# A change to a kernel

A Trainium2 kernel in Tile. Each change is traced through the code before it is run; then its result is given, and at the end why.

## The inputs

From the reference program:

~~~python
D_MODEL = 1024
BATCH = 1
SEQ = 256
DEPTH = 2
CTX_LEN = 256
GRID_W = 64
MLA_HEADS = 8
QK_NOPE_DIM = 64
QK_ROPE_DIM = 32
QK_HEAD_DIM = QK_NOPE_DIM + QK_ROPE_DIM
V_HEAD_DIM = 64
Q_LORA_RANK = 256
KV_LORA_RANK = 128
MLA_OUT = MLA_HEADS * V_HEAD_DIM
CONV_DIM = 512
CONV_K = 3
IN_SPLITS = [Q_LORA_RANK,
             Q_LORA_RANK + KV_LORA_RANK,
             Q_LORA_RANK + KV_LORA_RANK + QK_ROPE_DIM,
             Q_LORA_RANK + KV_LORA_RANK + QK_ROPE_DIM + CONV_DIM,
             Q_LORA_RANK + KV_LORA_RANK + QK_ROPE_DIM + 2 * CONV_DIM]
D_IN = Q_LORA_RANK + KV_LORA_RANK + QK_ROPE_DIM + 3 * CONV_DIM
KV_COL_START = Q_LORA_RANK
KV_COL_END = Q_LORA_RANK + KV_LORA_RANK + QK_ROPE_DIM
MIX_WIDTH = MLA_OUT + CONV_DIM
D_FF = 2816
N_MOD = 9
ROPE_BASE = 10000.0
EPS = 1e-6
Q_BLOCK = 128
ATTN_SCALE = 1.0 / math.sqrt(QK_HEAD_DIM)
DEPTH_2 = 1
D_MIX = D_MODEL
ML_HEADS = 4
ML_HEAD_DIM = 128
ML_WIDTH = ML_HEADS * ML_HEAD_DIM
HG_HEADS = 4
CONV_W = 3
def setup_inputs(seed=0):
    out = dict(first_inputs(seed))
    for name, value in second_inputs(seed + 1).items():
        if name != "x":
            out[name + "_2"] = value
    return out
def setup_inputs(seed=0):
    import zlib
    import numpy as np
    out = dict(_drawn_inputs(seed))
    spreads = {}
    factors = {'ctx': 3.245,
     'b_ada': 3.037,
     'q_norm_w': 8.0,
     'kv_norm_w': 8.0,
     'norm1_w_2': 2.976,
     'mlstm_norm_w_2': 14.704,
     'hgrn_lb_logits_2': 8.0,
     'hgrn_norm_w_2': 3.113,
     'norm2_w_2': 6.541}
    for name, (base, spread) in spreads.items():
        noise = np.random.default_rng([zlib.crc32(name.encode()), seed]).standard_normal(out[name].shape)
        drawn = base * np.exp(spread * noise) if base else spread * noise
        out[name] = __import__('jax').numpy.asarray(drawn.astype(out[name].dtype))
    for name, factor in factors.items():
        out[name] = (out[name] * factor).astype(out[name].dtype)
    return out
~~~

## The kernel

This version passes the check below. Parts that the changes do not touch are left out, as marked.

~~~python
import math
from collections import deque
from contextlib import ExitStack
import numpy as np
import concourse.bass as bass
import concourse.tile as tile
from concourse import mybir
F32 = mybir.dt.float32
F32R = mybir.dt.float32r
I32 = mybir.dt.int32
U8 = mybir.dt.uint8
AF = mybir.ActivationFunctionType
# ... lines 13 to 15 left out
P = 128
T = 256
D = 1024
KD = 8
FF = 2816
NF = 22
# ... lines 22 to 25 left out
CHUNKS = [(0, 6), (6, 12), (12, 18), (18, 22)]
CTX = slice(0, T)
LAT = slice(T, 2 * T)
ALL = slice(0, 2 * T)
BOTH = [(CTX, 0), (LAT, 1)]
# ... lines 31 to 36 stand in the diff
    def __init__(self):
        self.cols, self.at, self.n = [], {}, 0
    def add(self, name, a):
        a = np.ascontiguousarray(a, np.float32)
        assert a.shape[0] == P
        self.at[name] = (self.n, a.shape[1])
        self.cols.append(a)
        self.n += a.shape[1]
    def array(self):
        return np.concatenate(self.cols, axis=1)
def _ktiles(w):
    K, M = w.shape
# ... lines 49 to 57 stand in the diff
    ar = (t // 64).astype(np.float32)[None, :] * inv[:, None]
    ac = (t % 64).astype(np.float32)[None, :] * inv[:, None]
    cos = np.concatenate([np.cos(ar), np.cos(ar), np.cos(ac), np.cos(ac)], axis=0)
    sin = np.concatenate([-np.sin(ar), np.sin(ar), -np.sin(ac), np.sin(ac)], axis=0)
    return cos.astype(np.float32), sin.astype(np.float32)
_SWAP = np.concatenate([np.arange(8, 16), np.arange(0, 8), np.arange(24, 32), np.arange(16, 24)])
def _layout(a):
    a = {k: np.asarray(v) for k, v in a.items()}
    out = {}
    out["xT"] = np.ascontiguousarray(
        np.concatenate([a["ctx"][0], a["x"][0]], axis=0).T.reshape(KD, P, 2 * T))
    out["c2T"] = np.ascontiguousarray(a["ctx_2"][0].T.reshape(KD, P, T))
    pk = _Pack()
    out["cc"] = np.concatenate([np.stack([_fm(a["c_ctx"]), _fm(a["c"][0])], axis=2).reshape(P, 16),
                                np.stack([_fm(a["c_ctx_2"]), _fm(a["c_2"][0])], axis=2).reshape(P, 16)], axis=1)
    pk.add("ident", np.eye(P, dtype=np.float32))
    pk.add("norm_w", _fm(a["norm_w"]))
    pk.add("b_ada", _fm(a["b_ada"]))
# ... lines 76 to 81 left out
    rope = np.zeros((P, T), np.float32)
# ... lines 83 to 85 left out
    pk.add("b_mod", _fm(a["b_mod_2"]))
    pk.add("norm1_w", _fm(a["norm1_w_2"]))
    pk.add("norm2_w", _fm(a["norm2_w_2"]))
    pk.add("final2_w", _fm(a["final_norm_w_2"]))
    gb = a["mlstm_gate_b_2"][0].reshape(4, 4)
    pk.add("gate_b", np.concatenate([np.tile(gb[i], 8) for i in (0, 2, 1, 3)])[:, None])
    pk.add("mconv", _fm(a["mlstm_conv_w_2"]))
    pk.add("mnorm", _fm(a["mlstm_norm_w_2"]))
    pk.add("hnorm", _fm(a["hgrn_norm_w_2"]))
    pk.add("fconv", _fm(a["ffn_conv_w_2"]))
    s, t = np.arange(P)[:, None], np.arange(P)[None, :]
    pk.add("tri", np.concatenate([np.where(s > t, BIG, 0.0), np.where(s < t, BIG, 0.0)], axis=1))
    out["pk"] = pk.array()
# ... lines 99 to 105 stand in the diff
            out[f"wfo{n}{i}"] = _ktiles(a[f"w_ffn{n}_out"][i])
        w = a["w_in"][i]
        kpe = w[:, 384:416]
        w = np.concatenate([w[:, 256:384], kpe, kpe, kpe, kpe[:, _SWAP], w[:, :256], w[:, 416:]], axis=1)
        out[f"win{i}"] = _ktiles(w)
        u = a["w_uq"][i].reshape(256, 8, 96)
        u = np.concatenate([u, u[:, :, 64:][:, :, _SWAP]], axis=2).reshape(256, 1024)
        out[f"wuq{i}"] = np.ascontiguousarray(u.reshape(2, P, 2, 4, P).transpose(2, 1, 3, 0, 4))
        kv = a["w_ukv"][i].reshape(128, 8, 128)
        out[f"wukv{i}"] = np.ascontiguousarray(
            np.concatenate([kv[:, :, :64].reshape(128, 512), kv[:, :, 64:].reshape(128, 512)], axis=1))
# ... lines 117 to 123 stand in the diff
    h = w[:, 2064:]
    out["w2"] = _ktiles(np.concatenate(
        [g, h[:, :512], h[:, 512:1536], w[:, 512:1024], w[:, :512], w[:, 1536:2048], h[:, 2048:]], axis=1))
    out["w2v"] = np.stack([_moving(h[:, 1536:2048]), _moving(w[:, 1024:1536])])
    out["wo2"] = _ktiles(a["w_out_2"][0])
    w = a["w_up_2"][0]
    out["wup"] = np.stack([_ktiles(w[:, :FF]), _ktiles(w[:, FF:])], axis=1)
    out["wdn"] = _ktiles(a["w_down_2"][0])
    return out, pk.at
class Trunk:
    def __init__(self, ctx, tc, aps, at):
        self.tc, self.nc, self.a, self.at = tc, tc.nc, aps, at
        pool = lambda name, bufs, **k: ctx.enter_context(tc.tile_pool(name=name, bufs=bufs, **k))
        self.cp = pool("cp", 1)
        self.xp = pool("xp", 8)
        self.ap = pool("ap", 21)
        self.wr = pool("wr", 5)
        self.ws = pool("ws", 4)
        self.tmp = pool("tmp", 8)
# ... lines 143 to 149 stand in the diff
        self.ones = self.cp.tile([P, T], F32, name="ones")
# ... lines 151 to 157 stand in the diff
        nc.sync.dma_start(out=self.pk[:, :n], in_=self.a["pk"][:, :n])
        self.ident = self.col("ident", 0, P)
        return lambda: nc.sync.dma_start(out=self.pk[:, n:], in_=self.a["pk"][:, n:])
    def col(self, name, i=0, n=1):
        o, _ = self.at[name]
        return self.pk[:, o + i:o + i + n]
    def ps(self, tag="B"):
        return self.pp.tile([P, 512], F32, tag=tag, name="ps", bufs={"A": 4, "B": 2, "O": 1}[tag])
    def next_ps(self):
        self.turn += 1
        return "OAB"[self.turn % 3]
    def slot(self, shape, dt=F32, name="a", tag="a"):
        return self.ap.tile([P] + list(shape), dt, tag=tag, name=name, **({"bufs": 4} if tag == "e" else {}))
    def pair(self, tag="a"):
        return self.slot([2, 512], F32R, "pr", tag)
    def tb(self, n=512, name="tb"):
        return self.tmp.tile([P, n], F32, tag="t", name=name)
    def ub(self, name="ub"):
        return self.tmp.tile([P, 512], F32, tag="u", name=name, bufs=2)
    def sm(self, n, name="sm"):
        return self.small.tile([P, n], F32, tag="s", name=name)
    def acc(self):
        return self.accp.tile([P, 512], F32, tag="acc", name="acc")
    def raw(self, src, shape, tag="wr"):
        t = (self.wr if tag == "wr" else self.ap).tile([P] + list(shape), F32, tag=tag, name="wr")
        self.nc.sync.dma_start(out=t, in_=src)
        return t
    def weight(self, src, a, b, pool=False):
        return self.split_w(self.raw(src, [a, b]), a, b, pool)
    def split_w(self, raw, a, b, pool=False, tag="ws"):
        nc = self.nc
        w = (self.ws if tag == "ws" else self.ap).tile([P, 2, a, b], F32R, tag=tag, name="ws")
        nc.scalar.copy(w[:, 0], raw)
        (nc.gpsimd if pool else nc.vector).tensor_tensor(out=w[:, 1], in0=raw, in1=w[:, 0], op=ALU.subtract)
# ... lines 192 to 197 left out
        mm(ps, sh, mh, start=start, stop=False)
        mm(ps, sh, ml, start=False, stop=False)
        mm(ps, sl, mh, start=False, stop=stop)
    def proj(self, h, w, sl, tag="B", hsl=None):
        ps = self.ps(tag)
# ... lines 203 to 207 left out
    def proj_n(self, h, ws, sls, tags):
        pss = [self.ps(t) for t in tags]
        n = len(h)
        for sl in sls:
            for k0, k1 in ((0, n - 5), (n - 5, n)):
                order = [(k, i) for k in range(k0, k1) for i in range(len(ws))]
                for k, i in order if k0 == 0 else sorted(order, key=lambda o: o[1]):
# ... lines 215 to 217 left out
        return pss
    def silu_c(self, name):
        nc = self.nc
        c32 = self.cp.tile([P, 2 * KD + 30], F32, name="c32_" + name)
        nc.vector.memset(c32, 0.0)
# ... lines 223 to 233 stand in the diff
            ps = box["ps"]
            for k, wt in zip((k0, k0 + 1), wts):
                for j in range(4):
                    nc.tensor.matmul(ps[32 * j:32 * j + 32], c32[:, 2 * k:2 * k + 32], wt[:, j, :],
                                     start=k == 0, stop=k == KD - 1)
            if k0 < KD - 2:
                return
# ... lines 241 to 249 stand in the diff
        while self.done < n and self.queue:
            self.done += 1
            load, piece = self.queue.popleft()
            piece(self.loaded.popleft() if self.loaded else load("wr"))
# ... lines 254 to 290 stand in the diff
            nc.scalar.activation(acc[:, sl], src[:, sl], AF.Square, scale=w)
        else:
            sq = self.tb(512, "sq")
            nc.scalar.activation(sq[:, sl], src[:, sl], AF.Square, scale=w)
            (nc.gpsimd if pool else nc.vector).tensor_tensor(out=acc[:, sl], in0=acc[:, sl], in1=sq[:, sl],
                                                             op=ALU.add)
    def rsqrt_small(self, ms, n):
# ... lines 298 to 303 left out
        for _ in range(3):
# ... lines 305 to 308 left out
    def rsmall(self, acc, n, sl):
        nc = self.nc
        c0, c1 = sl.start // P, sl.stop // P
        nt = c1 - c0
        ps = self.ps("A")
        for c in range(c0, c1):
            nc.tensor.matmul(ps[:, c - c0:c - c0 + 1], acc[:, c * P:c * P + P], self.ones[:, 0:1],
# ... lines 316 to 319 left out
    def spread(self, r, nt, sl):
        nc = self.nc
        dg = self.tb(512, "dg")
        nc.vector.tensor_tensor(out=dg[:, :nt * P].rearrange("p (c t) -> p c t", t=P),
                                in0=self.ident.unsqueeze(1).to_broadcast([P, nt, P]),
                                in1=r.unsqueeze(2).to_broadcast([P, nt, P]), op=ALU.mult)
        pr = self.ps("A")
        nc.tensor.matmul(pr[:, sl], self.ones[:, 0:P], dg[:, :nt * P], start=True, stop=True)
        return pr
    def rstat(self, acc, n, sl):
        return self.spread(self.rsmall(acc, n, sl), (sl.stop - sl.start) // P, sl)
    def modulate(self, h, x, r, A, sh, k, sl, s):
# ... lines 332 to 335 left out
        nc.scalar.activation(h[k][:, 0, sl], t[:, sl], AF.Identity, bias=sh[:, k, s:s + 1])
        nc.vector.scalar_tensor_tensor(out=h[k][:, 1, sl], in0=t[:, sl], scalar=sh[:, k, s:s + 1],
                                       in1=h[k][:, 0, sl], op0=ALU.add, op1=ALU.subtract)
    def norms(self, x, A, sh, streams, each=None, bg=0, pre=None):
        acc = self.acc()
        if len(streams) > 1:
            self.ahead(bg)
        h, todo = [], []
        for i, (sl, s) in enumerate(streams):
            for m in range(KD):
                if each:
                    each(m, sl, s)
                self.sumsq(acc, x[m], sl, m == 0, pool=len(streams) > 1)
                if pre and i == len(streams) - 1 and m == 3:
                    self.pre = [self.weight(src, KD, P) for src in pre]
                    self.ahead(bg)
                if todo:
                    h.append(self.pair())
                    todo.pop(0)()
            r = self.rstat(acc, D, sl)
            todo = [lambda k=k, r=r, sl=sl, s=s: self.modulate(h, x, r, A, sh, k, sl, s) for k in range(KD)]
            if i == len(streams) - 1:
                self.bg(bg)
        for f in todo:
            if len(h) < KD:
                h.append(self.pair())
            f()
        return h
    def residual(self, ps, x, gate, m, streams):
        for sl, s in streams:
            self.nc.vector.scalar_tensor_tensor(out=x[m][:, sl], in0=ps[:, sl], scalar=gate[:, m, s:s + 1],
                                                in1=x[m][:, sl], op0=ALU.mult, op1=ALU.add)
    def down_group(self, src, k0, nk, m0, nm, pool=False):
        return self.split_w(self.raw_group(src, k0, nk, m0, nm), nm * nk, P, pool)
    def raw_group(self, src, k0, nk, m0, nm):
        raw = self.wr.tile([P, nm * nk, P], F32, tag="wr", name="wr")
        self.nc.sync.dma_start(out=raw.rearrange("p (m k) c -> p m k c", k=nk),
                               in_=src[m0:m0 + nm, :, k0:k0 + nk, :].rearrange("m p k c -> p m k c"))
        return raw
    def down(self, x, acts, w, j, m, sl, gate, streams, tag=None, hsl=None):
        ps = self.proj(acts, w[:, :, j:j + len(acts), :], sl, tag or self.next_ps(), hsl)
        self.residual(ps, x, gate, m, streams)
    def tail(self, x, acts, src, k0, gate, hsl=None, pool=False):
        nk = len(acts)
        nm = KD // nk
        ws = []
        for g in range(nk):
            if 2 * g < nk:
                w = self.down_group(src, k0, nk, nm * g, nm, pool)
                ws += [w[:, :, nk * i:nk * i + nk] for i in range(nm)]
            else:
                raw = self.raw_group(src, k0, nk, nm * g, nm)
                for i in range(0, nm, 4 // nk):
                    w = self.split_w(raw[:, nk * i:nk * i + 4], 4, P, pool, "a")
# ... lines 390 to 396 stand in the diff
                n = ups(f)
                up(f, acts[f - c0:f - c0 + n])
# ... lines 399 to 415 stand in the diff
            n = len(out)
            ws = self.pre if f == 0 else [self.weight(wi[f, u], KD, P) for u in range(2)]
            if f == 0 and self.begun:
                pss, self.begun = self.begun, None
                for ps, w in zip(pss, ws):
                    for k in range(4, KD):
                        self.mm3(ps, w[:, 0, k, :], w[:, 1, k, :], h[k][:, 0], h[k][:, 1], False, k == KD - 1)
            else:
                pss = self.proj_n(h, ws, [s[0] for s in streams] if f == 0 else [sl],
                                  ["A", "A", "B", "B"] if n == 2 else ["AAB"[f % 3]] * 2)
            for i, a in enumerate(out):
                sg = self.tb(512, "sg")
                nc.scalar.activation(sg[:, sl], pss[2 * i][:, sl], AF.Silu)
                nc.vector.tensor_tensor(out=sg[:, sl], in0=sg[:, sl], in1=pss[2 * i + 1][:, sl], op=ALU.mult)
                self.split(sg[:, sl], a, sl)
        return self.ffn(x, sl, lambda f: 2 if f == 0 else 1, up, wo, gate, streams, bg)
    def small_norm(self, src, n, nw, sl):
        nc = self.nc
        acc = self.acc()
        for i, s in enumerate(src):
            self.sumsq(acc, s, sl, i == 0)
        r = self.rstat(acc, n, sl)
        out = []
        for i, s in enumerate(src):
# ... lines 440 to 444 left out
            out.append(pr)
        return out
    def rope(self, ps, out):
        nc = self.nc
        rp = self.col("rope", 0, T)
        t = self.tb(512, "rp")
# ... lines 451 to 457 stand in the diff
        streams = BOTH if full else ONLY_LAT
        W = lambda j: self.weight(win[j], KD, P)
        conv = []
        cw = self.col("conv_w", 12 * li, 12)
        s0 = 0 if full else 1
        v3 = lambda t: t.rearrange("p (s t) -> p s t", t=T)[:, s0:]
        def conv_tile(j):
            gc = self.proj(h, W(8 + j), osl)
            u = self.ub("cu")
# ... lines 467 to 469 left out
            y = self.ub("cy")
# ... lines 471 to 473 left out
            for tap, o, i in ((0, slice(1, T), slice(0, T - 1)), (2, slice(0, T - 1), slice(1, T))):
                nc.vector.scalar_tensor_tensor(out=v3(y)[:, :, o], in0=v3(u)[:, :, i],
                                               scalar=cw[:, 4 * tap + j:4 * tap + j + 1], in1=v3(y)[:, :, o],
                                               op0=ALU.mult, op1=ALU.add)
            yield
            gb = self.proj(h, W(4 + j), osl)
            nc.vector.tensor_tensor(out=y[:, osl], in0=y[:, osl], in1=gb[:, osl], op=ALU.mult)
# ... lines 481 to 487 stand in the diff
                yield from conv_tile(j)
            for g in range(4):
                w = self.down_group(wo, 4, 4, 2 * g, 2)
# ... lines 491 to 497 stand in the diff
                next(fill, None)
        lat = self.slot([2, 512], name="lat", tag="e")
        lat2 = self.slot([2, 512], name="lat2", tag="e")
        ws = self.pre
        if full:
# ... lines 503 to 510 left out
        for i, cq in enumerate(cqs):
            nc.scalar.copy(lat2[:, i, osl], cq[:, osl])
        step()
        kvn, = self.small_norm([lat[:, 0]], 128, self.col("kv_norm_w", li, 1), ALL)
        cqn = self.small_norm([lat2[:, 0], lat2[:, 1]], 256, self.col("q_norm_w", 2 * li, 2), osl)
        step()
        wkv = self.weight(self.a[f"wukv{li}"].rearrange("p (k m) -> p k m", m=512), 2, 512)
        kt, qt, vt = [], [], []
        for j in range(4):
            ps = self.ps("A")
            jj = slice(P * j, P * j + P)
            self.mm3(ps, wkv[:, 0, 0, jj], wkv[:, 1, 0, jj], kvn[:, 0], kvn[:, 1], True, True)
            k2 = self.slot([2, 512], name="kt")
            for o in range(2):
                nc.scalar.copy(k2[0:64, o], ps[64 * o:64 * o + 64])
                nc.gpsimd.tensor_copy(k2[64:96, o], krot[64:96])
                kt.append(k2[:, o])
        step()
        for j in range(4):
            ps = self.ps("A")
            jj = slice(P * j, P * j + P)
# ... lines 532 to 535 left out
            vt.append(v2[:, j % 2])
        for hd in range(HEADS):
            if hd % 4 == 0:
                wq = self.weight(self.a[f"wuq{li}"][hd // 4].rearrange("p h k m -> p (h k) m"), KD, P)
# ... lines 540 to 546 left out
            qt.append(q)
        att, pos = [], {}
        units = [(pr, tq) for pr in range(4) for tq in range(0 if full else 2, 4)]
        def weights(pr, tq):
            n = (2 if tq < 2 else 4) * P
            pes = []
            for hd in (2 * pr, 2 * pr + 1):
                S = self.ps("A")
# ... lines 555 to 560 left out
                nc.scalar.activation(pe[:, :n], S[:, :n], AF.Exp, bias=st[:, 1:2], scale=ATTN_SCALE,
# ... lines 562 to 565 left out
                pes.append(pe)
            return pes
        def apply(pr, tq, pes):
# ... lines 569 to 574 left out
            for o, pe in enumerate(pes):
                pt = self.ps("A")
# ... lines 577 to 583 left out
                pts.append(s)
# ... lines 585 to 594 left out
            att.append(a)
        pes = weights(*units[0])
        for i, u in enumerate(units):
            step(1 if full else 2)
# ... lines 599 to 602 left out
        for g in range(2):
            w = self.down_group(wo, 0, 2, 4 * g, 4)
            for i in range(4):
                self.down(x, att[:2], w, 2 * i, 4 * g + i, osl, gate, streams)
        return self.tail(x, att[2:], wo, 2, gate)
    def start(self):
# ... lines 609 to 611 left out
        for m in range(KD):
            t = self.xp.tile([P, 512], F32, tag="x", name="x")
            nc.sync.dma_start(out=t, in_=self.a["xT"][m])
            x.append(t)
# ... lines 616 to 619 left out
    def first_vector(self, half, v, tag):
        nc = self.nc
        mod, A = self.mod[0], self.A[0]
        fs = slice(4 * half, 4 * half + 4)
        ps = self.pp.tile([P, 256], F32, tag="G", name="pg", bufs=1) if tag == "G" else self.ps(tag)
        for q in range(4):
            wt = self.raw(self.a["wstart"][half, v, q].rearrange("p k j n -> p (k j) n"), [8, P], "a")
            for k in range(2):
                for j in range(4):
                    nc.tensor.matmul(ps[32 * j:32 * j + 32, :P], self.c32[:, 4 * q + 2 * k:4 * q + 2 * k + 32],
                                     wt[:, 4 * k + j], start=q + k == 0, stop=q + k == 4)
        tr = self.tmp.tile([P, 256], F32, tag="g", name="gtr", bufs=1)
        nc.vector.transpose(out=tr[:, :P], in_=ps[:, :P])
        tr = tr[:, :P].rearrange("p (f i) -> p f i", i=32)
        nc.vector.tensor_tensor(
            out=mod[:, v, fs], in0=tr[:, :, 0:2],
            in1=self.col("b_ada", 8 * v + 4 * half, 4).unsqueeze(2).to_broadcast([P, 4, 2]), op=ALU.add)
        if v:
            self.gain(A[:, 0, fs], mod[:, 1, fs], self.col("norm_w", 4 * half, 4))
    def first_norm(self, x):
        acc = self.acc()
        self.first_vector(0, 1, "G")
        self.first_vector(0, 0, "O")
        for m in range(KD):
            self.sumsq(acc, x[m], ALL, m == 0)
        r = self.rstat(acc, D, ALL)
        wi = self.a["wfi10"]
        self.pre = [self.weight(wi[f, u], KD, P) for f in range(2) for u in range(2)]
        h = [self.pair() for _ in range(KD)]
        def half(k0):
            for k in range(k0, k0 + 4):
                for sl, s in BOTH:
                    self.modulate(h, x, r, self.A[0][:, 0], self.mod[0][:, 0], k, sl, s)
        half(0)
        self.begun = [self.ps(t) for t in "AABB"]
        for k in range(4):
            for i, (ps, w) in enumerate(zip(self.begun, self.pre)):
                if (k, i) == (2, 0):
                    self.first_vector(1, 1, "G")
# ... lines 659 to 661 left out
        half(4)
        return h
    def layers(self):
        nc = self.nc
        x, h = self.start()
# ... lines 667 to 683 stand in the diff
            self.sumsq(acc, x[k], CTX, k == 0)
        rc = self.sm(2, "rc")
        nc.vector.tensor_copy(rc, self.rsmall(acc, D, CTX))
        return x, each, rc
    def lower_bound(self):
        nc = self.nc
        l0, l1 = self.col("lb", 0, 8), self.col("lb", 8, 8)
        c1 = self.cp.tile([P, 8], F32, name="c1")
# ... lines 692 to 699 left out
        nc.vector.tensor_tensor(out=c1, in0=e1, in1=mx, op=ALU.mult)
        nc.vector.tensor_scalar(out=c1, in0=c1, scalar1=1.0 - 2.0 ** -23, scalar2=0.5, op0=ALU.min, op1=ALU.mult)
        self.c1 = c1
    def dwconv(self, y, ps, name, stride, j, lat, ctx=None):
        nc = self.nc
        w = lambda dy, dx: self.col(name, (3 * (dy + 1) + dx + 1) * stride + j)
        sl = slice(ctx.start if ctx else lat.start, lat.stop)
        nc.scalar.activation(y[:, sl], ps[:, sl], AF.Identity, scale=w(0, 0))
        v = lambda t: t[:, lat].rearrange("p (r c) -> p r c", c=64)
        cut = lambda d, n: (slice(max(0, -d), n - max(0, d)), slice(max(0, d), n - max(0, -d)))
        for dy in (0, -1, 1):
            for dx in (0, -1, 1):
                if dy == 0 and dx == 0:
                    continue
# ... lines 714 to 725 left out
    def head_out(self, ss, ht, gates, nw, out):
# ... lines 727 to 732 left out
        for hd in range(4):
            pt = self.ps("A")
# ... lines 735 to 741 left out
            nc.scalar.activation(out[hd][:, 0], g, AF.Copy, scale=nwh[:, hd:hd + 1])
            nc.vector.scalar_tensor_tensor(out=out[hd][:, 1], in0=g, scalar=nwh[:, hd:hd + 1],
                                           in1=out[hd][:, 0], op0=ALU.mult, op1=ALU.subtract)
    def block2(self, x, each, rc):
        nc = self.nc
        tt, stt, ts = nc.vector.tensor_tensor, nc.vector.scalar_tensor_tensor, nc.vector.tensor_scalar
        mm, act = nc.tensor.matmul, nc.scalar.activation
        self.lower_bound()
# ... lines 750 to 757 stand in the diff
        acc, acc2 = self.acc(), self.acc()
        fw = self.col("final_w", 0, 8)
        for m in range(KD):
            each(m, LAT, 1)
            self.sumsq(acc, x[m], LAT, m == 0)
            self.sumsq(acc2, x[m], LAT, m == 0, fw[:, m:m + 1], pool=True)
# ... lines 764 to 770 stand in the diff
        for i, a_ in enumerate((acc, acc2)):
            for c in range(2):
                mm(ps[:, 2 * i + c:2 * i + c + 1], a_[:, T + c * P:T + c * P + P], self.ones[:, 0:1],
                   start=True, stop=True)
        ms = self.sm(4, "ms")
        ts(out=ms, in0=ps[:, 0:4], scalar1=1.0 / D, scalar2=None, op0=ALU.mult)
        ts(out=ms[:, 0:2], in0=ms[:, 0:2], scalar1=EPS, scalar2=None, op0=ALU.add)
# ... lines 778 to 780 left out
        tt(out=dg.rearrange("p (c t) -> p c t", t=P), in0=self.ident.unsqueeze(1).to_broadcast([P, 4, P]),
           in1=rr.unsqueeze(2).to_broadcast([P, 4, P]), op=ALU.mult)
        pr = self.ps("A")
        mm(pr, self.ones[:, 0:P], dg, start=True, stop=True)
        for k in range(KD):
            t = self.tb(512, "nt")
            stt(out=t[:, LAT], in0=x[k][:, LAT], scalar=fA[:, k, 1:2], in1=pr[:, LAT], op0=ALU.mult, op1=ALU.mult)
            act(h[k][:, 0, LAT], t[:, LAT], AF.Identity, bias=mod[:, 0, k, 1:2])
            stt(out=h[k][:, 1, LAT], in0=t[:, LAT], scalar=mod[:, 0, k, 1:2], in1=h[k][:, 0, LAT],
                op0=ALU.add, op1=ALU.subtract)
        for k in range(KD):
            stt(out=x[k][:, LAT], in0=x[k][:, LAT], scalar=fw[:, k:k + 1], in1=pr[:, CTX], op0=ALU.mult, op1=ALU.mult)
        b2 = Block2(self, x)
        first = self.proj_n(h, ws, [CTX, LAT], "AABB")
        b2.gates(first[0])
        for i in range(8):
            b2.z(first[i + 1] if i < 3 else self.proj(h, W(5 + i), ALL), i // 4, i % 4)
# ... lines 798 to 804 left out
        W = lambda j, pool=False: self.weight(self.a["w2"][j], KD, P, pool)
        def values(which):
            pv = []
            def part(q):
# ... lines 809 to 811 left out
                for kk in range(2):
                    hk = h[2 * q + kk]
                    for j in range(4):
                        jj = slice(j * P, j * P + P)
# ... lines 816 to 820 left out
        mk = [lambda hd=hd: b2.mk_(self.proj(h, W(13 + hd, True), ALL, "A"), hd) for hd in range(4)]
        mq = [lambda hd=hd: b2.mq_(self.proj(h, W(17 + hd), LAT, "A"), hd) for hd in range(4)]
        mo = [lambda hd=hd: b2.mo_(self.proj(h, W(21 + hd), LAT, "A"), hd) for hd in range(4)]
        hg = [lambda hd=hd: b2.hg_(self.proj(h, W(25 + hd), LAT, "A"), hd) for hd in range(4)]
        lv = [lambda i=i: b2.level(i) for i in range(9)]
# ... lines 826 to 833 stand in the diff
        def out_h(g):
            w = self.down_group(wo2, 4, 4, 2 * g, 2)
            for i in range(2):
                self.down(x, b2.mix[4:], w, 4 * i, 2 * g + i, LAT, mod[:, 2], ONLY_LAT, "A", hl)
# ... lines 838 to 844 left out
        mo[1]()
        b2.finish_h()
        b2.mlstm1(2)
        mo[2]()
# ... lines 849 to 866 stand in the diff
            if n == 2:
                pss = self.proj_n(h, ws, [LAT], "AABB")
            else:
                pss = [self.proj(h, w, LAT, "AAB"[f % 3]) for w in ws]
            for i, a in enumerate(out):
                ys = []
                for gu in range(2):
                    y = self.tb(512, "y")
                    self.dwconv(y, pss[2 * i + gu], "fconv", 44, 22 * gu + f + i, LAT)
                    ys.append(y[:, LAT])
                act(ys[0], ys[0], AF.Silu)
                tt(out=ys[0], in0=ys[0], in1=ys[1], op=ALU.mult)
                self.split(ys[0], a, LAT)
        each = self.ffn(x, LAT, lambda f: 2 if f == 0 else 1, up, self.a["wdn"], mod[:, 5], ONLY_LAT, pool=8)
        acc = self.acc()
        for m in range(KD):
            each(m, LAT, 1)
            self.sumsq(acc, x[m], LAT, m == 0)
        r = self.rstat(acc, D, LAT)
        fw = self.col("final2_w", 0, 8)
        for m in range(KD):
# ... lines 888 to 892 left out
class Block2:
    def __init__(self, t, x):
        self.t, self.nc, self.c1 = t, t.nc, t.c1
        self.mh, self.hh = [u[:, CTX] for u in x[:4]], [u[:, CTX] for u in x[4:]]
        self.ssm, self.ssh = (t.cp.tile([P, 8], F32, name=n) for n in ("ssm", "ssh"))
        self.hq = t.slot([4, T], name="hq")
        self.kc, self.kl, self.bc, self.bl = ([None, None] for _ in range(4))
# ... lines 900 to 902 left out
    def gates(self, pg):
# ... lines 904 to 906 left out
        gb = t.col("gate_b")
        H, F, B = slice(0, 64), slice(0, 32), slice(32, 64)
        gi, gf = t.slot([2, 512], name="gi"), t.slot([2, 512], name="gf")
        ig, bs, lf, l2 = gi[:, 0], gi[:, 1], gf[:, 0], gf[:, 1]
        act(ig[H], pg[0:64], AF.Identity, bias=gb[0:64])
        act(lf[H], pg[64:128], AF.Identity, bias=gb[64:128])
        act(l2[H], lf[H], AF.Abs)
        act(l2[H], l2[H], AF.Tanh, scale=0.5)
        act(l2[H], l2[H], AF.Ln, scale=0.5, bias=0.5)
# ... lines 916 to 918 left out
        for src, dst, op in ((lf, bs, ALU.add), (a, mx, ALU.max)):
            if op == ALU.max:
                tt(out=a[H], in0=ig[H], in1=bs[H], op=ALU.subtract)
            for r, parts in ((F, [(src[F, CTX], dst[F, CTX], dst[F, T - 1:T]), (src[F, LAT], dst[F, LAT], None)]),
                             (B, [(rv(src, CTX), rv(dst, CTX), dst[B, 0:1]), (rv(src, LAT), rv(dst, LAT), None)])):
                init = 0.0
                for s, o, nxt in parts:
                    if op == ALU.max:
                        scan(out=o, data0=s, data1=s, initial=init, op0=op, op1=op)
                    else:
                        scan(out=o, data0=t.ones[r, :T], data1=s, initial=init, op0=ALU.mult, op1=op)
# ... lines 930 to 934 left out
        pc = t.ps("A")
# ... lines 936 to 942 left out
        act(self.cols[:, 256:], pc[:, 256:384], AF.Exp, scale=-1.0)
    def twice_silu(self, out, src):
        th = self.t.tb(512, "th")[:, :src.shape[-1]]
        self.nc.scalar.activation(th, src, AF.Tanh, scale=0.5)
# ... lines 947 to 949 left out
    def z(self, ps, d, hd):
        t, nc = self.t, self.nc
        if hd == 0:
            self.kc[d], self.kl[d] = t.slot([4, T], name="kc"), t.slot([4, T], name="kl")
            self.nc1 = t.sm(4, "nc1")
            nc.vector.tensor_scalar(out=self.nc1, in0=self.c1[:, 4 * d:4 * d + 4], scalar1=-1.0, scalar2=None,
                                    op0=ALU.mult)
        th = t.tb(512, "th")
        nc.scalar.activation(th, ps, AF.Tanh, scale=0.5)
# ... lines 959 to 970 left out
    def ctx(self, d):
        t, nc = self.t, self.nc
        ek, eq = t.slot([4, T], name="ek", tag="e"), t.slot([4, T], name="eq", tag="e")
        last = T - 1 if d == 0 else 0
        for hd in range(4):
            nc.scalar.activation(ek[:, hd], self.bc[d][:, hd], AF.Exp, scale=-1.0,
                                 bias=self.bc[d][:, hd, last:last + 1])
# ... lines 978 to 986 left out
            ps = t.ps("A")
# ... lines 988 to 1024 left out
        for half in range(2):
            ps = t.ps("A")
# ... lines 1027 to 1055 left out
        po = t.ps("A")
# ... lines 1057 to 1091 left out
    def mlstm1(self, hd):
# ... lines 1093 to 1096 left out
        S = [t.ps("A"), t.ps("A")]
# ... lines 1098 to 1102 left out
        for d in range(2):
            row = 32 * d + hd
# ... lines 1105 to 1121 left out
            for s in range(2):
                cs = slice(0, T) if s == fs else slice(s * P, s * P + P)
# ... lines 1124 to 1126 left out
    def mlstm2(self, hd):
        t, nc = self.t, self.nc
        tt, stt, ts = nc.vector.tensor_tensor, nc.vector.scalar_tensor_tensor, nc.vector.tensor_scalar
# ... lines 1130 to 1140 left out
        for q in range(2):
            for d in range(2):
                row = 32 * d + hd
# ... lines 1144 to 1159 left out
        for _ in range(4):
# ... lines 1161 to 1177 left out
    arrays, at = _layout(inputs)
# ... lines 1179 to 1189 left out
~~~

## The check

Each version is built for the chip and then run in the instruction-level simulator with its race detector on. The run must end, and the outputs must be finite and agree with the reference within bounds. A version can fail by a data race, a semaphore race, a deadlock, NaN or inf, wrong values, a read of memory that it has not written, or a refusal by the build. The simulator fills memory that was never written with NaN and refuses most reads of bytes that still belong to an earlier tile. Tile gives a tile its slot at its first write; tiles of one tag take their slots in the order in which the code first writes them, while other ready work may be reordered; a deadlock over slots is found when the kernel is built.

## Change 1, to the kernel above

~~~diff
--- before.py
+++ after.py
@@ -31,6 +31,9 @@
 ONLY_LAT = [(LAT, 1)]
 ONLY_CTX = [(CTX, 0)]
 BIG = 1e30
+PE_VECS = [(0, 2), (0, 7), (0, 8), (1, 4), (2, 1), (2, 2), (2, 3), (2, 4), (2, 5)]
+DVE_VECS = [(0, 3, 2), (0, 4, 2), (0, 5, 2), (0, 6, 2), (1, 0, 2), (1, 1, 2), (1, 2, 2), (1, 3, 2),
+            (1, 5, 1), (1, 6, 1), (1, 7, 1), (1, 8, 1), (2, 0, 2)]
 def _fm(v):
     return np.moveaxis(np.asarray(v).reshape(-1, P), 1, 0)
 class _Pack:
@@ -49,9 +52,11 @@
     return np.ascontiguousarray(w.reshape(K // P, P, M // P, P).transpose(2, 1, 0, 3))
 def _moving(w):
     return np.ascontiguousarray(w.reshape(4, 2, P, 512).transpose(0, 2, 1, 3))
-def _gemv(w, nv):
-    w = w.reshape(8, P, nv, 8, 4, 32)
-    return np.ascontiguousarray(w.transpose(2, 0, 1, 4, 3, 5))
+def _gemv(w):
+    return w.reshape(8, P, 8, 4, 32).transpose(0, 1, 3, 2, 4)
+def _gemv_rows(w, rows):
+    w = w.reshape(8, P, 2, 512)
+    return (w.transpose(2, 0, 1, 3) if rows == 2 else w.transpose(0, 2, 1, 3)).reshape(8, 2, P, 512)
 def _rope_tables():
     t = np.arange(T)
     inv = (10000.0 ** (-np.arange(0, 16, 2, dtype=np.float64) / 16)).astype(np.float32)
@@ -99,7 +104,6 @@
     lev = [((s ^ t) >= h) & ((s ^ t) < 2 * h) for h in (32, 16, 8, 4, 2, 1)] + [s == t]
     out["msk"] = np.ascontiguousarray(np.stack(lev, axis=1).astype(np.float32))
     for i in range(2):
-        out[f"wada{i}"] = _gemv(a["w_ada"][i], 9)
         for n in (1, 2):
             w = a[f"w_ffn{n}_in"][i]
             out[f"wfi{n}{i}"] = np.stack([_ktiles(w[:, :FF]), _ktiles(w[:, FF:])], axis=1)
@@ -117,7 +121,9 @@
         out[f"wo{i}"] = _ktiles(a["w_out"][i])
     w = a["w_ada"][0][:, :2 * D].reshape(4, 2, P, 2, 2, 4, 4, 32)
     out["wstart"] = np.ascontiguousarray(w.transpose(4, 3, 0, 2, 1, 6, 5, 7)).reshape(2, 2, 4, P, 2, 4, P)
-    out["wmod"] = _gemv(a["w_mod_2"][0], 6)
+    vec = lambda li, v: (a["w_ada"][li] if li < 2 else a["w_mod_2"][0])[:, v * D:v * D + D]
+    out["wvp"] = np.stack([_gemv(vec(li, v)) for li, v in PE_VECS])
+    out["wvd"] = np.stack([_gemv_rows(vec(li, v), rows) for li, v, rows in DVE_VECS])
     w = a["w_in_2"][0]
     g = w[:, 2048:2064].reshape(D, 4, 4)
     g = np.concatenate([np.tile(g[:, i], (1, 8)) for i in (0, 2, 1, 3)], axis=1)
@@ -143,7 +149,7 @@
         self.accp = pool("accp", 2)
         self.small = pool("small", 24)
         self.pp = pool("pp", 4, space=PSUM)
-        self.turn, self.done = 0, 8
+        self.turn, self.done, self.done2 = 0, 0, 0
         nc = self.nc
         self.cc = self.cp.tile([P, 32], F32, name="cc")
         nc.sync.dma_start(out=self.cc, in_=aps["cc"])
@@ -151,7 +157,7 @@
         nc.vector.memset(self.ones, 1.0)
         self.pk = self.cp.tile([P, aps["pk"].shape[1]], F32, name="pk")
         self.msk = self.cp.tile([P, 7, P], U8, name="msk")
-        self.queue, self.loaded = deque(), deque()
+        self.queue, self.loaded, self.queue2, self.loaded2 = deque(), deque(), deque(), deque()
     def constants(self):
         nc = self.nc
         n = self.at["lb"][0]
@@ -223,11 +229,11 @@
         o = 16 * (name == "c2")
         nc.scalar.activation(c32[:, :2 * KD], self.cc[:, o:o + 16], AF.Silu)
         return c32
-    def modvec(self, c32, w, v, bias, out, then=None):
+    def modvec(self, c32, w, bias, out, then):
         nc = self.nc
         box = {}
         def load(k0, tag):
-            return [self.raw(w[v, k].rearrange("p j f i -> p j (f i)"), [4, 256], tag) for k in (k0, k0 + 1)]
+            return [self.raw(w[k].rearrange("p j f i -> p j (f i)"), [4, 256], tag) for k in (k0, k0 + 1)]
         def piece(k0, wts):
             if k0 == 0:
                 box["ps"] = self.pp.tile([P, 256], F32, tag="G", name="pg", bufs=1)
@@ -241,9 +247,9 @@
             tr = self.tmp.tile([P, 256], F32, tag="g", name="gtr", bufs=1)
             nc.vector.transpose(out=tr, in_=ps)
             nc.vector.tensor_tensor(
-                out=out, in0=tr.rearrange("p (f i) -> p f i", i=32)[:, :, 0:2], in1=bias().unsqueeze(2).to_broadcast([P, 8, 2]), op=ALU.add)
-            if then:
-                then()
+                out=out, in0=tr.rearrange("p (f i) -> p f i", i=32)[:, :, 0:2],
+                in1=bias().unsqueeze(2).to_broadcast([P, 8, 2]), op=ALU.add)
+            then()
         for k in range(0, KD, 2):
             self.queue.append((lambda tag, k=k: load(k, tag), lambda wts, k=k: piece(k, wts)))
     def bg(self, n):
@@ -254,37 +260,79 @@
     def ahead(self, n):
         for load, _ in list(self.queue)[len(self.loaded):max(n - self.done, 0)]:
             self.loaded.append(load("a"))
+    def modvec2(self, c32, w, rows, bias, out, then):
+        nc = self.nc
+        box = {}
+        def load(i):
+            ts = [self.ub("gw") for _ in range(2)]
+            for j, t in enumerate(ts):
+                nc.sync.dma_start(out=t, in_=w[i, j])
+            return ts
+        def piece(i, wts):
+            i0 = i % 4 if rows == 2 else i
+            if i0 == 0:
+                box["acc"] = [self.acc() for _ in range(2)]
+            for j, wt in enumerate(wts):
+                for a, k, row in ([(0, 2 * i0 + j, 0), (1, 2 * i0 + j, 1)] if rows == 2 else [(j, i, 1)]):
+                    acc, c = box["acc"][a], c32[:, 2 * k + row:2 * k + row + 1]
+                    if k == 0:
+                        nc.vector.tensor_scalar(out=acc, in0=wt, scalar1=c, scalar2=None, op0=ALU.mult)
+                    else:
+                        nc.vector.scalar_tensor_tensor(out=acc, in0=wt, scalar=c, in1=acc, op0=ALU.mult, op1=ALU.add)
+        def total(half):
+            ps = self.pp.tile([P, 256], F32, tag="G", name="pg", bufs=1)
+            for a, acc in enumerate(box["acc"]):
+                for f in range(4):
+                    c = 2 * f + a if rows == 2 else 4 * a + f
+                    nc.tensor.matmul(ps[:, c:c + 1], acc[:, f * P:f * P + P], self.ones[:, 0:1], start=True, stop=True)
+            o = out[:, 4 * half:4 * half + 4] if rows == 2 else out
+            n = 8 // rows
+            nc.vector.tensor_tensor(out=o, in0=ps[:, 0:8].rearrange("p (f r) -> p f r", r=rows),
+                                    in1=bias()[:, 4 * half:4 * half + n].unsqueeze(2).to_broadcast([P, n, rows]),
+                                    op=ALU.add)
+            if half or rows == 1:
+                then()
+        for i in range(8):
+            self.queue2.append((lambda i=i: load(i), lambda wts, i=i: piece(i, wts)))
+            if i == 7 or (i == 3 and rows == 2):
+                self.queue2.append((None, lambda wts, i=i: total(i // 4 if rows == 2 else 0)))
+    def bg2(self, n):
+        while self.done2 < n and self.queue2:
+            self.done2 += 1
+            load, piece = self.queue2.popleft()
+            if load is None:
+                piece(None)
+                continue
+            wts = self.loaded2.popleft() if self.loaded2 else load()
+            piece(wts)
+            for load, _ in list(self.queue2)[:2]:
+                if load is not None:
+                    self.loaded2.append(load())
+                    break
     def modulations(self):
         nc = self.nc
         self.c32 = c32 = self.silu_c("c")
-        c32b = self.silu_c("c2")
-        self.mod, self.A = [], []
-        for li in range(2):
-            mod = self.cp.tile([P, 9, KD, 2], F32, name=f"mod{li}")
-            A = self.cp.tile([P, 3, KD, 2], F32, name=f"A{li}")
-            self.mod.append(mod)
-            self.A.append(A)
-            for v in range(0 if li else 2, 9):
-                def then(v=v, li=li, mod=mod, A=A):
-                    if v % 3 == 1:
-                        self.gain(A[:, v // 3], mod[:, v], self.col("norm_w", 24 * li + 8 * (v // 3), 8))
-                    if v in (2, 8):
-                        nc.vector.tensor_scalar(out=mod[:, v], in0=mod[:, v], scalar1=0.5, scalar2=None, op0=ALU.mult)
-                self.modvec(c32, self.a[f"wada{li}"], v, lambda v=v, li=li: self.col("b_ada", 72 * li + 8 * v, 8),
-                            mod[:, v], then)
-        mod = self.cp.tile([P, 6, KD, 2], F32, name="mod2")
-        A = self.cp.tile([P, 2, KD, 2], F32, name="A2")
-        self.mod.append(mod)
-        self.A.append(A)
-        for v in range(6):
-            def then(v=v, mod=mod, A=A):
+        cs = [c32, c32, self.silu_c("c2")]
+        self.mod = [self.cp.tile([P, n, KD, 2], F32, name=f"mod{i}") for i, n in enumerate((9, 9, 6))]
+        self.A = [self.cp.tile([P, n, KD, 2], F32, name=f"A{i}") for i, n in enumerate((3, 3, 2))]
+        def vec(li, v, rs, add):
+            out = self.mod[li][:, v, :, rs]
+            def then():
                 if v % 3 == 1:
-                    self.gain(A[:, v // 3], mod[:, v], self.col("norm1_w" if v == 1 else "norm2_w", 0, 8))
-            self.modvec(c32b, self.a["wmod"], v, lambda v=v: self.col("b_mod", 8 * v, 8), mod[:, v], then)
+                    w = (self.col("norm_w", 24 * li + 8 * (v // 3), 8) if li < 2 else
+                         self.col("norm1_w" if v == 1 else "norm2_w", 0, 8))
+                    self.gain(self.A[li][:, v // 3, :, rs], out, w)
+                if li < 2 and v in (2, 8):
+                    nc.vector.tensor_scalar(out=out, in0=out, scalar1=0.5, scalar2=None, op0=ALU.mult)
+            add(lambda: self.col("b_ada", 72 * li + 8 * v, 8) if li < 2 else self.col("b_mod", 8 * v, 8), out, then)
+        for i, (li, v) in enumerate(PE_VECS):
+            vec(li, v, slice(0, 2), lambda *a, i=i, li=li: self.modvec(cs[li], self.a["wvp"][i], *a))
+        for i, (li, v, rows) in enumerate(DVE_VECS):
+            vec(li, v, slice(2 - rows, 2),
+                lambda *a, i=i, li=li, rows=rows: self.modvec2(cs[li], self.a["wvd"][i], rows, *a))
     def gain(self, out, scale, w):
-        self.nc.vector.scalar_tensor_tensor(out=out, in0=scale, scalar=1.0,
-                                            in1=w.unsqueeze(2).to_broadcast([P, w.shape[1], 2]), op0=ALU.add,
-                                            op1=ALU.mult)
+        self.nc.vector.scalar_tensor_tensor(out=out, in0=scale, scalar=1.0, in1=w.unsqueeze(2).to_broadcast(out.shape),
+                                            op0=ALU.add, op1=ALU.mult)
     def sumsq(self, acc, src, sl, first, w=1.0, pool=False):
         nc = self.nc
         if first:
@@ -390,7 +438,7 @@
                     ws += [w[:, :, nk * j:nk * j + nk] for j in range(4 // nk)]
         return lambda m, sl, s: self.down(x, acts, ws[m], 0, m, sl, gate, [(sl, s)], hsl=hsl)
     def ffn(self, x, sl, ups, up, wo, gate, streams, bg=(0, 0), pool=0):
-        pend, f, n0 = [], 0, self.done
+        pend, f, n0, d0 = [], 0, self.done, self.done2
         for c0, c1 in CHUNKS:
             acts = [self.pair("e" if i < 2 else "a") for i in range(c1 - c0)]
             while f < c1:
@@ -399,17 +447,15 @@
                 f += n
                 while len(pend) >= max(c1 - f + 1, 1):
                     pend.pop(0)()
-                if c0 == 0:
-                    self.bg(n0 + (bg[0] - n0) * f / c1)
-                else:
-                    self.bg(bg[0] + (bg[1] - bg[0]) * (f - CHUNKS[1][0]) / (NF - CHUNKS[1][0]))
+                self.bg(n0 + (bg[0] - n0) * f / CHUNKS[0][1])
+                self.bg2(d0 + (bg[1] - d0) * f / (NF - 2))
             if c1 == NF:
                 return self.tail(x, acts, wo, c0, gate, pool=pool)
             def one(m, c0=c0, c1=c1, acts=acts):
                 w = self.weight(wo[m, :, c0:c1, :], c1 - c0, P, m < pool)
                 self.down(x, acts, w, 0, m, sl, gate, streams)
             pend = [lambda m=m, one=one: one(m) for m in range(KD)]
-    def swiglu(self, x, h, wi, wo, gate, streams, bg):
+    def swiglu(self, x, h, wi, wo, gate, streams, bg=(0, 0)):
         nc = self.nc
         sl = slice(streams[0][0].start, streams[-1][0].stop)
         def up(f, out):
@@ -451,7 +497,7 @@
         nc.vector.tensor_tensor(out=t[64:96, :T], in0=ps[64:96, LAT], in1=rp[64:96], op=ALU.mult)
         nc.vector.tensor_tensor(out=t[64:96, T:], in0=ps[96:128, LAT], in1=rp[96:128], op=ALU.mult)
         nc.vector.tensor_tensor(out=out[64:96, LAT], in0=t[64:96, :T], in1=t[64:96, T:], op=ALU.add)
-    def mixer(self, li, x, h, gate, full, bg):
+    def mixer(self, li, x, h, gate, full):
         nc = self.nc
         win, wo = self.a[f"win{li}"], self.a[f"wo{li}"]
         osl = ALL if full else LAT
@@ -481,7 +527,6 @@
             c = self.pair("e" if j < 2 else "a")
             self.split(y[:, osl], c, osl)
             conv.append(c)
-            self.bg(bg[0])
             yield
         def beneath():
             for j in range(4):
@@ -491,7 +536,6 @@
                 for i in range(2):
                     self.down(x, conv, w, 4 * i, 2 * g + i, osl, gate, streams, "B")
                     yield
-                self.bg(bg[0] + (bg[1] - bg[0]) * (g + 1) / 4)
         fill = beneath()
         def step(n=1):
             for _ in range(n):
@@ -667,17 +711,17 @@
         (m0, m1, m2), (A0, A1, A2) = self.mod, self.A
         w = lambda n: (self.a[f"wfi{n}"], self.a[f"wfo{n}"])
         up = lambda n: [self.a[f"wfi{n}"][f, u] for f in range(2) for u in range(2)]
-        each = self.swiglu(x, h, *w("10"), m0[:, 2], BOTH, (12, 20))
-        h = self.norms(x, A0[:, 1], m0[:, 3], BOTH, each, 25, [self.a["win0"][j] for j in range(4)])
-        each = self.mixer(0, x, h, m0[:, 5], True, (26, 32))
-        h = self.norms(x, A0[:, 2], m0[:, 6], BOTH, each, 37, up("20"))
-        each = self.swiglu(x, h, *w("20"), m0[:, 8], BOTH, (38, 44))
-        h = self.norms(x, A1[:, 0], m1[:, 0], BOTH, each, 49, up("11"))
-        each = self.swiglu(x, h, *w("11"), m1[:, 2], BOTH, (50, 56))
-        h = self.norms(x, A1[:, 1], m1[:, 3], BOTH, each, 61, [self.a["win1"][j] for j in range(4)])
-        each = self.mixer(1, x, h, m1[:, 5], False, (62, 68))
-        h = self.norms(x, A1[:, 2], m1[:, 6], ONLY_LAT, each, 72, up("21"))
-        each = self.swiglu(x, h, *w("21"), m1[:, 8], ONLY_LAT, (74, 80))
+        each = self.swiglu(x, h, *w("10"), m0[:, 2], BOTH, (4, 40))
+        h = self.norms(x, A0[:, 1], m0[:, 3], BOTH, each, 8, [self.a["win0"][j] for j in range(4)])
+        each = self.mixer(0, x, h, m0[:, 5], True)
+        h = self.norms(x, A0[:, 2], m0[:, 6], BOTH, each, 12, up("20"))
+        each = self.swiglu(x, h, *w("20"), m0[:, 8], BOTH, (12, 80))
+        h = self.norms(x, A1[:, 0], m1[:, 0], BOTH, each, 16, up("11"))
+        each = self.swiglu(x, h, *w("11"), m1[:, 2], BOTH, (16, 126))
+        h = self.norms(x, A1[:, 1], m1[:, 3], BOTH, each, 20, [self.a["win1"][j] for j in range(4)])
+        each = self.mixer(1, x, h, m1[:, 5], False)
+        h = self.norms(x, A1[:, 2], m1[:, 6], ONLY_LAT, each, 24, up("21"))
+        each = self.swiglu(x, h, *w("21"), m1[:, 8], ONLY_LAT)
         acc = self.acc()
         for k in range(KD):
             nc.sync.dma_start(out=x[k][:, CTX], in_=self.a["c2T"][k])
@@ -750,8 +794,7 @@
         mod, A = self.mod[2], self.A[2]
         raw = self.raw(self.a["msk"], [7, P])
         nc.vector.tensor_copy(self.msk, raw)
-        self.bg(80)
-        self.ahead(84)
+        self.ahead(28)
         h = [self.pair() for _ in range(KD)]
         pc = self.spread(rc, 2, CTX)
         W = lambda j: self.weight(self.a["w2"][j], KD, P)
@@ -764,7 +807,7 @@
             self.modulate(h, x, pc, A[:, 0], mod[:, 0], m, CTX, 0)
             if m == 3:
                 ws = [W(j) for j in (0, 5, 6, 7)]
-        self.bg(84)
+        self.bg(28)
         fA = self.cp.tile([P, KD, 2], F32, name="fA")
         tt(out=fA, in0=A[:, 0], in1=fw.unsqueeze(2).to_broadcast([P, KD, 2]), op=ALU.mult)
         ps = self.ps("A")
@@ -826,8 +869,7 @@
         v0, v1 = values(0), values(1)
         order = [v0[0], lv[0], mk[0], v0[1], lv[1], mk[1], v0[2], lv[2], mk[2], v0[3], lv[3], mk[3],
                  v1[0], lv[4], mq[0], lv[5], v1[1], lv[6], mq[1], v1[2], lv[7], mq[2], lv[8], v1[3], mq[3]]
-        for i, f in enumerate(order):
-            self.bg(84 + i // 3)
+        for f in order:
             f()
         hl = slice(0, T)
         wo2 = self.a["wo2"]
@@ -849,18 +891,18 @@
         b2.mlstm2(1)
         mo[3]()
         b2.mlstm1(3)
-        self.ahead(92)
+        self.ahead(32)
         out_h(0)
         b2.mlstm2(2)
         out_h(1)
         b2.mlstm2(3)
         out_h(2)
         out_h(3)
-        self.bg(92)
+        self.bg(32)
         b2.finish_m()
         wup = self.a["wup"]
         h = self.norms(x, A[:, 1], mod[:, 3], ONLY_LAT, self.tail(x, b2.mix[:4], wo2, 0, mod[:, 2], hl),
-                       96, pre=[wup[f, u] for f in range(2) for u in range(2)])
+                       36, pre=[wup[f, u] for f in range(2) for u in range(2)])
         def up(f, out):
             n = len(out)
             ws = self.pre if f == 0 else [self.weight(wup[f, u], KD, P, True) for u in range(2)]
~~~

### Trace

1. Hunks in diff order.
- `PE_VECS` (9 vectors), `DVE_VECS` (13 vectors, with row counts).
- `_gemv` per vector; new `_gemv_rows`; `wada` and `wmod` become `wvp` and `wvd`.
- `done` starts at 0; `done2`, `queue2`, `loaded2` are added.
- `modvec` indexes `w[k]`.
- New `modvec2`, `bg2`: tags "u" (bufs 2), "acc" (bufs 2), PSUM "G" (bufs 1).
- `modulations`, `gain` rewritten; rows=1 vectors write only row 1.
- `ffn` calls `bg` and `bg2`; `mixer` loses its `bg` calls; `layers` and `block2` get new targets.

2. Layouts. `_gemv` gives [8, P, 4, 8, 32], the old per-vector order. With rows=2, `w.transpose(2, 0, 1, 3)` is [half, k, P, 512], reshaped so that i = 4·half + k//2 and j = k%2; `piece` uses k = 2·i0 + j, which matches. With rows=1 the order is [k, half, P, 512], and `piece` uses (a=j, k=i), which matches. In `total`, column 2f+a is (f, row) and 4a+f is feature tile 4·half+f. All eight columns are written with `start=True, stop=True` on disjoint columns; the Trainium skill, "PSUM — Partial Sum Buffer", states that such a start clears bits and keeps data.

3. Coverage. Layer 0: v0, v1 by `first_vector`, v2, v7, v8 on PE, v3 to v6 on DVE. Layer 1: v4 on PE, the rest on DVE. Block 2: v0 on DVE, v1 to v5 on PE. Vectors (1,5) to (1,8) get row 1 only; their readers are `mixer(1, ..., False)`, the `ONLY_LAT` norm and swiglu "21", all with s=1. `then` and `gain` use the `rs` slice, so row 0 is never read.

4. queue2 entries. A rows=2 vector has 10 entries (4 pieces, total, 4 pieces, total); rows=1 has 9. Sum: 8·10 + 4·9 + 10 = 126. Entry 40 ends (0,6), entry 80 ends (1,3), entry 126 ends (2,0). The target d0 + (bg[1]−d0)·f/20 is exact at f=20 but exceeds bg[1] at f=21 and 22.
- Swiglu "10": targets 40, 42, 44, so done2 = 44.
- Swiglu "20": 44 + 1.8f gives 80, 81.8, 83.6, so done2 = 84.
- Swiglu "11": 84 + 2.1f reaches 126 at f=20 and empties the queue.
- Later calls have bg[1]=0 and do nothing.
Every DVE vector is complete before its reader: (0,3) to (0,6) in "10", (1,0) to (1,3) in "20", the rest in "11".

5. What the overshoot leaves open. Entries 41 to 44 of swiglu "10" are the pieces i=0..3 of (1,0). At i0=0, `box["acc"] = [self.acc() for _ in range(2)]` takes two tiles, both written at k=0 by `tensor_scalar`. Entry 45 is `total(0)`, their last reader, and it is traced only at the next `bg2`, inside swiglu "20" at f=2 (target 47.6). `accp = pool("accp", 2)`, so both "acc" slots stay held until then.

6. Does anything need an "acc" slot in between? `norms` opens with `acc = self.acc()`, first written by `sumsq(acc, x[m], sl, m == 0)`. That tile comes after the two accumulators in code order, so it needs one of them released, which needs `total(0)`'s matmuls to have run. The question is whether `total(0)` can be scheduled early, since ready work may be reordered. Its reads are the two accumulators and `ones`, which are ready. Its write is a new "G" tile.

7. Order of first writes on tag "G". Between entry 44 and entry 45 the code writes other "G" tiles:
- `norms(..., each, 8, ...)` ends with `self.bg(8)`: done goes 4→8, vector (0,7), whose piece at k0=0 takes a "G" tile.
- The next `norms` with 12 runs vector (0,8), another "G" tile.
The tile of `total(0)` is third, and with bufs=1 it follows both. Can those two run without the blocked norm? Their matmuls read `c32` and raw weights only. For (0,7), `ahead(8)` loads eight tiles of tag "a" at the top of the first norm; these depend on earlier slots only. For (0,8), `ahead(12)` loads tag "a" tiles at the top of the second norm, after `mixer(0)`.

8. Following (0,8). Its "a" tiles are first written after every earlier "a" tile in code order. Those include `h.append(self.pair())` of the first norm, written by `modulate` from `r = self.rstat(acc, D, sl)`, and `kt`, the q tiles and conv pairs of the mixer, all computed from `h`. The chain is: norm's `acc` → r → h (tag "a") → weight tiles of (0,8) (tag "a", later) → "G" tile of (0,8) → "G" tile of `total(0)` → release of the accumulators → norm's `acc`. Each link is a data dependence or a first-write order within a tag, so the cycle holds on every schedule.

9. A second cycle on tag "u". After piece i=3 (entry 44), `for load, _ in list(self.queue2)[:2]` skips the total entry (load None) and prefetches piece i=4: two `self.ub("gw")` tiles written by DMA. `ub` has bufs=2, so both slots are held until piece i=4 reads them, at entry 46. That piece has i0=0 and writes new "acc" tiles, which come in code order after the norm's `acc` and both `small_norm` accumulators of `mixer(0)`, and after the second norm's `acc`. Meanwhile `conv_tile` takes `self.ub("cu")` and `self.ub("cy")`, which wait for a "u" slot. The second norm's `acc` sums x after the mixer's residuals, which need `conv`. Chain: cu → conv → x → second norm's `acc` → piece-4 accumulators → release of gw → cu. This cycle would stand even had done2 stopped at 40, since the prefetch after entry 39 takes piece 0 of (1,0), which also writes fresh accumulators.

10. PE queue targets. 36 entries. `self.bg(n0 + (bg[0]-n0)*f/6)` now runs at every f. Swiglu "10": 4f/6 reaches 4 at f=6 and 14.67 at f=22, so done = 15. This corrects step 7: (0,2), (0,7), (0,8) and three pieces of (1,4) are traced inside swiglu "10".

11. Redo of steps 7 and 8 with done=15. The "G" tile of (1,4) is taken when done passes 12, at f=19 (12.67), and is read by the transpose only in its fourth piece. At f=19 `bg2` targets 38; at f=20 entry 40, `total(1)` of (0,6), needs the next "G" tile and waits for (1,4)'s release. The fourth piece is traced later: `bg(8)` and `bg(12)` do nothing; swiglu "20" has a falling target 15 − 0.5f; it runs at `norms(..., 16, ...)`, with weights from `ahead(16)` on tag "a", first written after all h and act tiles of swiglu "20". Those h tiles read `m0[:, 6]`, whose second half is written by that `total(1)`. Also entries 41 to 44 and the first norm's `acc` wait for the accumulators that `total(1)` releases. Chain: `total(1)` → "G" slot → piece 4 of (1,4) → "a" order → h → norm's `acc` → `total(1)`. The chain of step 8 is replaced by this one; step 9 is unaffected.

12. New operands. `tensor_scalar` and `scalar_tensor_tensor` use fp32 SBUF tiles starting at partition 0 and a [P,1] scalar from `c32`; the add reads one PSUM input. No new pool or tag is added, and the new tiles are no larger than those already on their tags, so space does not grow.

13. Weighing. Layouts, coverage and operands close. The slot cycles on "G" (step 11) and "u" (step 9) are certain on every schedule, and a slot deadlock is found at build, before any value is computed. The forecast is a deadlock.

Verdict before the run: it deadlocks (chance of passing: 3 in 100).

### Result

The version deadlocked.

~~~text
DeadlockException: Deadlock detected!
Tile acc_2941 (needed by I-2943, InstTensorScalarPtr from kernel.py::279) is waiting for a slot of tag 'acc' (without tag= or offset=, a tile's tag is its name) of pool 'accp' (bufs=2); all of that tag's slots are held by acc_2491, acc_2492.
Tile gw_2947 (needed by I-2949, InstDMACopy from kernel.py::269) is waiting for a slot of tag 'u' of pool 'tmp' (bufs=2); all of that tag's slots are held by gw_2836, gw_2837.
Tile pg_2840 (needed by I-2841, InstMatmult from kernel.py::287) is waiting for a slot of tag 'G' of pool 'pp' (bufs=1); all of that tag's slots are held by pg_2704.
Tile ws_3359 (needed by I-3360, InstTensorCopy from kernel.py::196) is waiting for a slot of tag 'ws' (without tag= or offset=, a tile's tag is its name) of pool 'ws' (bufs=4); all of that tag's slots are held by ws_3080, ws_3344, ws_3349, ws_3354.
Tile wr_3949 (needed by I-3950, InstDMACopy from kernel.py::189) is waiting for a slot of tag 'wr' (without tag= or offset=, a tile's tag is its name) of pool 'wr' (bufs=5); all of that tag's slots are held by wr_3357, wr_3715, wr_3817, wr_3852, wr_3893.
If the tiles on a line above must be live at the same time, raise bufs= for their tag or give some of them another tag.
  line 1227, in kernel: with tile.TileContext(nc) as tc:
~~~

## Trying a fix

Steps 9 and 11 found it. `pg_2704` is the "G" tile of (1,4) blocking `total(1)`'s `pg_2840`; `acc_2491` and `acc_2492` await that total; `gw_2836` and `gw_2837` are the next vector's prefetch. Both ramps and the prefetch must stop at the call's own target.

~~~diff
--- before.py
+++ after.py
@@ -297,5 +297,5 @@
             if i == 7 or (i == 3 and rows == 2):
                 self.queue2.append((None, lambda wts, i=i: total(i // 4 if rows == 2 else 0)))
-    def bg2(self, n):
+    def bg2(self, n, end):
         while self.done2 < n and self.queue2:
             self.done2 += 1
@@ -306,5 +306,5 @@
             wts = self.loaded2.popleft() if self.loaded2 else load()
             piece(wts)
-            for load, _ in list(self.queue2)[:2]:
+            for load, _ in list(self.queue2)[:min(2, end - self.done2)]:
                 if load is not None:
                     self.loaded2.append(load())
@@ -448,6 +448,6 @@
                 while len(pend) >= max(c1 - f + 1, 1):
                     pend.pop(0)()
-                self.bg(n0 + (bg[0] - n0) * f / CHUNKS[0][1])
-                self.bg2(d0 + (bg[1] - d0) * f / (NF - 2))
+                self.bg(n0 + (bg[0] - n0) * min(f, CHUNKS[0][1]) / CHUNKS[0][1])
+                self.bg2(d0 + (bg[1] - d0) * min(f, NF - 2) / (NF - 2), bg[1])
             if c1 == NF:
                 return self.tail(x, acts, wo, c0, gate, pool=pool)
~~~

The queues now stop at 4, then at 40, 80 and 126, each after a total, and entry 39 prefetches nothing, so no "G", "acc" or "u" tile of a background vector outlives its swiglu. No tile is added. Inside swiglu "10" a total still waits for (0,2), whose pieces need neither "acc" nor "u". The main risk is `ahead(32)`, which now loads eight "a" tiles amid partly unprinted block 2 code. A pass is likelier than not. Chance of passing: 77 in 100.

The patched version passed the check.

The pass confirms that ending both ramps and the prefetch on the call's own target removes the deadlock, and that `ahead(32)` fits in the "a" slots. The three limits were run together, so the need for each alone is not proven; the patched version was not run on a chip. The patch cures the fault. It gives up the PE pieces after f=6 and the prefetch across the end of a swiglu. No other printed place needs mending.

## Why change 1 failed

The rule comes from the code and the message: when every slot of a tag is held, the last reader of one of the held tiles must not depend on a tile that waits for such a slot. One held tile that can be released is enough.

Before the change, the formula beyond the first chunk ended exactly on `bg[1]`. Targets such as 25 or 37 could still leave a vector open, with its "G" tile held. That was harmless, because `ffn` had no second user of "G" and the background work used neither "acc" nor "u".

On a chip. The build stops while the instructions are being ordered, so no program exists and nothing reaches a chip.

The trace in hindsight. The forecast was right. Step 11 decided it, after step 10 recounted `done` as 15.

Step 7 is false where it says "done goes 4→8"; `done` is already 15 and `bg(8)` does nothing. Step 8 rests on it: (0,8) is not loaded by `ahead(12)` but inside swiglu "10". Steps 10 and 11 withdrew both. For the same reason no "G" tile is written between entries 44 and 45, and `ahead(8)` loads nothing there.

Step 6 is false where it calls the two accumulators of `total(0)` ready. The message shows `acc_2941`, an accumulator of (1,0), still waiting for a slot held by those of (0,6), as step 11 says of entries 41 to 44.

Step 9's second cycle, "gw" prefetched across the mixer, was not run alone. The patched version lacks it: `min(2, end - self.done2)` is 1 after entry 39, which covers only the `total` entry, and that entry loads nothing. It also lacks the overshoot of step 5.

Step 10 takes `done` as 0 at the start of swiglu "10", which assumes that the left-out lines of `start` and `first_norm` do not call `bg`; the tile numbers in the message agree with that count.

To carry over. When a background queue is paced by an interpolated target inside a loop, evaluate the target at the last trip and check that it, and any prefetch, does not leave the queue holding every slot of a tag when the last readers of all those held tiles depend, directly or through other tags, on later code that waits for such a slot.
